# A change to a kernel

A Trainium2 kernel in raw Bass. Each change is traced through the code before it is run; then its result is given, and at the end why.

## The inputs

From the reference program:

~~~python
D_MODEL = 1024
BATCH = 1
SEQ = 256
DEPTH = 1
MEM_LEN = 256
MEM_HEADS = 4
MEM_HEAD_DIM = D_MODEL // MEM_HEADS
A_HEADS = 8
A_HEAD_DIM = 64
A_WIDTH = A_HEADS * A_HEAD_DIM
MOBA_BLOCK = 256
MOBA_TOPK = 3
B_HEADS = 4
B_QK_DIM = 64
B_V_DIM = 2 * B_QK_DIM
B_QK_WIDTH = B_HEADS * 2 * B_QK_DIM
B_WIDTH = B_HEADS * B_V_DIM
MIX_WIDTH = A_WIDTH + B_WIDTH
IN_WIDTH = 3 * A_WIDTH + 2 * B_QK_WIDTH + B_WIDTH
IN_SPLITS = [A_WIDTH, 2 * A_WIDTH, 3 * A_WIDTH, 3 * A_WIDTH + B_QK_WIDTH, 3 * A_WIDTH + 2 * B_QK_WIDTH]
N_ATT_HEADS = A_HEADS + B_HEADS
REL_BUCKETS = 32
REL_MAX_DIST = 128
D_FF = -(-8 * D_MODEL // (3 * 256)) * 256
Q_BLOCK = 128
EPS = 1e-6
NEG_INF = -1e30
DEPTH_2 = 2
HEAD_DIM = 64
ATTN_Q_HEADS = 8
ATTN_KV_HEADS = 2
ATTN_GROUP = ATTN_Q_HEADS // ATTN_KV_HEADS
WINDOW = 128
ATTN_BLOCK = 128
ROPE_THETA = 10000.0
ATTN_WIDTH = ATTN_Q_HEADS * HEAD_DIM
KV_WIDTH = ATTN_KV_HEADS * HEAD_DIM
CONV_WIDTH = D_MODEL // 2
SHORT_CONV_K = 3
GLA_HEADS = 4
def setup_inputs(seed=0):
    out = dict(first_inputs(seed))
    for name, value in second_inputs(seed + 1).items():
        if name != "x":
            out[name + "_2"] = value
    return out
def setup_inputs(seed=0):
    import zlib
    import numpy as np
    out = dict(_drawn_inputs(seed))
    spreads = {}
    factors = {'moba_out_g': 3.037,
     'diff_subln_g': 3.437,
     'cross_norm_g': 8.0,
     'mem_norm_g': 8.0,
     'ffn_norm_g': 3.022,
     'ffn_conv_b_2': 3.083,
     'ple_norm_2': 5.677,
     'hy_q_norm_2': 8.0,
     'hy_k_norm_2': 8.0,
     'gla_gate_bias_2': 2.961,
     'gla_o_norm_2': 3.019,
     'hy_sinks_2': 6.493}
    for name, (base, spread) in spreads.items():
        noise = np.random.default_rng([zlib.crc32(name.encode()), seed]).standard_normal(out[name].shape)
        drawn = base * np.exp(spread * noise) if base else spread * noise
        out[name] = __import__('jax').numpy.asarray(drawn.astype(out[name].dtype))
    for name, factor in factors.items():
        out[name] = (out[name] * factor).astype(out[name].dtype)
    return out
~~~

## The kernel

This version passes the check below. Parts that the changes do not touch are left out, as marked.

~~~python
from contextlib import ExitStack
import math
import numpy as np
import concourse.bass as bass
from concourse import mybir
F32 = mybir.dt.float32
F32R = mybir.dt.float32r
I32 = mybir.dt.int32
U8 = mybir.dt.uint8
ALU = mybir.AluOpType
ACT = mybir.ActivationFunctionType
AX_X = mybir.AxisListType.X
P = 128
T = 256
TT = T // P
DM = 1024
KT = DM // P
FF = 2816
FT = FF // P
U = 3
CHUNK = 16 * P
# ... lines 22 to 44 left out
N_CONV = 2 * 3 * 2 * FT
CONVB_COL = CONV_COL + N_CONV
N_PCOLS = CONVB_COL + 2 * 2 * FT
PHASES = [("w_in", 12, 0), ("w_ck", 4, 0), ("w_out", 4, 0), ("w_cq", 4, 0), ("w_cv", 4, 0), ("w_co", 4, 0),
# ... lines 49 to 54 stand in the diff
for _name, _k, _over_k in PHASES:
    FIRST[_name], COUNT[_name], FIRST_OUT[_name] = _c, _k, _o
    _c += _k
    _o += 0 if _over_k else _k
CHUNKS = _c
class Counts:
    def __init__(self, engine):
        self.engine, self.taken, self.sent = engine, {}, {}
        self.per_turn = {}
    def next(self, sem, events=1):
        self.taken[sem] = self.taken.get(sem, 0) + events
        return self.taken[sem]
    def one(self, sem):
        self.sent[sem] = self.sent.get(sem, 0) + 1
        return 1
    def each(self, n, body, peel=3, ahead_of_loop=None):
        def counts():
            return [(d, s, v) for d in (self.taken, self.sent) for s, v in d.items()]
        peel = min(peel, n)
        for j in range(peel):
            before = {(id(d), s): v for d, s, v in counts()}
            body(j, j % U)
        turns = (n - peel) // U
        if turns < 2:
            turns = 0
        if turns:
            start = [(d, s, v, v - before.get((id(d), s), 0)) for d, s, v in counts() if s not in self.per_turn]
            start_turn = {s: self.taken[s] for s in self.per_turn}
            if ahead_of_loop:
                ahead_of_loop()
            with self.engine.Fori(0, turns) as turn:
                for s, v in start_turn.items():
                    self.taken[s] = turn * self.per_turn[s] + v
                for u in range(U):
                    for d, s, v, step in start:
                        if step:
                            d[s] = turn * (U * step) + (v + u * step)
                    body(turn * U + (peel + u), (peel + u) % U)
            for d, s, v, step in start:
                d[s] = v + turns * U * step
            for s, v in start_turn.items():
                self.taken[s] = turns * self.per_turn[s] + v
        for j in range(peel + turns * U, n):
            body(j, j % U)
def program(nc, io, out):
    with ExitStack() as stack:
        place = {"at": (nc.sbuf_base + 31) // 32 * 32}
        def at(name, offset, shape, dtype=F32):
            return nc.alloc_sbuf_tensor_at(name, [P] + shape, dtype, offset=offset)
# ... lines 104 to 109 left out
        w_hi = sb("w_hi", [U, CHUNK], F32R)
        w_lo = sb("w_lo", [U, CHUNK], F32R)
# ... lines 112 to 115 left out
        A, B = (a_hi, a_lo), (b_hi, b_lo)
# ... lines 117 to 132 left out
        both_g = sb("both_g", [KT])
# ... lines 134 to 145 left out
        H = place["at"]
# ... lines 147 to 149 left out
        KB = 1024
# ... lines 151 to 161 left out
        bias_rows = at("bias_rows", H + 24 * KB, [N_DIST])
        onehot = at("onehot", H + 42 * KB, [N_DIST])
        table = at("table", H + 43 * KB + 512, [ATT_HEADS])
        mem_t = at("mem_t", H + 44 * KB, [KT, T])
        q_mem = at("q_mem", H + 24 * KB, [KT, T])
        C = (at("c_hi", H + 32 * KB, [KT, T], F32R), at("c_lo", H + 44 * KB, [KT, T], F32R))
        scores_mem = at("scores_mem", H + 32 * KB, [8, T])
# ... lines 169 to 174 stand in the diff
        hid = at("hid", TR + 9 * KB, [U, T])
        CONV_T = 2 + T
        conv_in = at("conv_in", TR, [U, 2, CONV_T])
        conv_out = at("conv_out", TR + 6208, [U, 2, T])
# ... lines 179 to 182 left out
        p_hi = at("p_hi", H + 46 * KB, [2, T], F32R)
        p_lo = at("p_lo", H + 48 * KB, [2, T], F32R)
# ... lines 185 to 226 left out
        G = [stack.enter_context(nc.psum_tensor(f"g{i}", [P, 512], F32)) for i in range(U)]
        D = [stack.enter_context(nc.psum_tensor(f"d{i}", [P, 512], F32)) for i in range(5)]
        STAT = 4
        bias_dram = nc.dram_tensor("bias_dram", (SKEW, ATT_HEADS * N_DIST), F32, kind="Internal").ap()
        def sem(name):
            return stack.enter_context(nc.semaphore(name))
        loaded = [sem(f"loaded{i}") for i in range(U)]
        hi_done, lo_done = sem("hi_done"), sem("lo_done")
        piece_loaded = [sem(f"piece_loaded{i}") for i in range(4)]
        piece_hi, piece_lo, got_table = sem("piece_hi"), sem("piece_lo"), sem("got_table")
        chunk_done, evicted = sem("chunk_done"), sem("evicted")
        full_dve, full_act = sem("full_dve"), sem("full_act")
        drained_dve, drained_act = sem("drained_dve"), sem("drained_act")
        x_ready, x_gated = sem("x_ready"), sem("x_gated")
# ... lines 241 to 247 left out
        hid_done, hid_hi_done, hid_split = sem("hid_done"), sem("hid_hi_done"), sem("hid_split")
# ... lines 249 to 262 left out
        act_own, dve_own, pool_own = sem("act_own"), sem("dve_own"), sem("pool_own")
        def pcol(name, i=0):
            if not isinstance(name, str):
                return name[:, i:i + 1]
            c = PCOL[name] + i
            return par[:, c:c + 1]
# ... lines 269 to 276 left out
        def tile_at(ap, j):
            return flat(ap)[:, bass.ds(j * T, T)]
        def as_tiles(ap, width=T):
            return ap.rearrange("p (f t) -> p f t", t=width)
        def pair_at(ap, j):
            return as_tiles(flat(ap)[:, bass.ds(j * 2 * T, 2 * T)])
        def right_halves(ap, n):
            return ap.rearrange("p (b x t) -> p b x t", x=2, t=n)[:, :, 1, :]
        def score_bank(b, t):
            return b if t else (STAT, 0)[b]
        def maps_of(b, t):
            return range(b % 2 + 4 * (b // 2), 4 * (b // 2) + (4 if t else 8), 2)
# ... lines 289 to 294 stand in the diff
        def piece(c, i):
            n = CHUNK // PIECES[c]
            return slice(i * n, (i + 1) * n)
        def piece_count(c, i):
# ... lines 299 to 301 left out
        def _(sp):
            count = Counts(sp)
            def load(c, slot):
                if reused(c):
                    sp.wait_ge(lo_done, c - (U - 1))
                sp.dma_start(raw[:, slot, :], io["weights"][bass.ds(c, 1)].rearrange("o p c -> p (o c)")).then_inc(loaded[slot], 16)
# ... lines 308 to 344 left out
            sp.wait_ge(evicted, FIRST_OUT["hy_in"] + 2)
# ... lines 346 to 359 left out
            stream(FIRST["gla_in"], FIRST["down2"])
            sp.dma_start(p_in[:], io["p_t"][1]).then_inc(got_p, 16)
            stream(FIRST["down2"], CHUNKS)
            parts = [slice(0, 2), slice(2, 4), slice(4, 6), slice(6, 7), slice(7, 8)]
            for i, part in enumerate(parts):
                sp.wait_ge(x_gated, len(parts) + i + 1)
                sp.dma_start(out[:, part, :], x[:, part, :]).then_inc(out_stored, 16)
            sp.wait_ge(out_stored, 16 * len(parts))
        @block.tensor
# ... lines 369 to 375 stand in the diff
            def fill(b, last, full, drained):
                if last is not None:
                    last.then_inc(full, 1)
                due[drained] = due.get(drained, 0) + 1
                free_at[b] = (drained, due[drained])
                return free_at[b]
            def mm(out, lhsT, rhs, start=True, stop=True):
                return pe.matmul(out, lhsT, rhs, start=start, stop=stop, skip_group_check=True)
            def turn(out, src, n=P):
                return pe.transpose(out, src, ident[0:n, 0:n])
            def chunk(name, j, jm, moving, fresh=False, between=None, at_k=None):
                c, n = j + FIRST[name], j + FIRST_OUT[name]
                slot, bank = (FIRST[name] + jm) % U, G[(FIRST_OUT[name] + jm) % U]
                pieces = PIECES[c] if isinstance(c, int) and c < len(PIECES) else 1
                if pieces == 1:
# ... lines 391 to 396 stand in the diff
                    elif pieces > 1 and k % (KT // pieces) == 0:
                        pe.wait_ge(piece_lo, piece_count(c, k // (KT // pieces)))
                    if k == at_k:
                        between()
                    if fresh:
                        pe.wait_ge(x_split, count.next(x_split))
                    for f in range(2):
                        cols = slice(k * 2 * P + f * P, k * 2 * P + (f + 1) * P)
                        to = bank[:, f * T:(f + 1) * T]
# ... lines 406 to 408 left out
                last.then_inc(chunk_done, 1)
            def chunk_halves(name, j, moving):
                c, n = j + FIRST[name], j + FIRST_OUT[name]
                slot = c % U
                pe.wait_ge(lo_done, c + 1)
# ... lines 414 to 424 left out
            def chunk_tokens(name, j, jm, x_parts, between=None, at_k=None):
                c, n = j + FIRST[name], j + FIRST_OUT[name]
                slot, bank = (FIRST[name] + jm) % U, G[(FIRST_OUT[name] + jm) % U]
                pe.wait_ge(lo_done, c + 1)
                pe.wait_ge(evicted, n - (U - 1))
                for k in range(KT):
                    if k == at_k:
                        between()
                    for t in range(TT):
                        to, cols = bank[:, t * 2 * P:(t + 1) * 2 * P], slice(k * 2 * P, (k + 1) * 2 * P)
                        x_hi, x_lo = (part[:, k, t * P:(t + 1) * P] for part in x_parts)
                        mm(to, x_hi, w_hi[:, slot, cols], k == 0 and t == 0, False)
                        mm(to, x_hi, w_lo[:, slot, cols], False, False)
                        last = mm(to, x_lo, w_hi[:, slot, cols], False, k == KT - 1)
                last.then_inc(chunk_done, 1)
            def turn_scale(scale, evictions):
                pe.wait_ge(evicted, evictions)
                acquire(STAT)
# ... lines 443 to 468 stand in the diff
                fill(bank, mm(D[bank][:, 0:T], ones, squares[0][:, 0:T]), full_dve, mean_done)
            def outputs(name, moving):
                def body(j, jm):
                    early = isinstance(j, int)
                    chunk(name, j, jm, moving, fresh=early and j == 0)
                    if early and j == 1:
                        norm_sum()
                count.each(COUNT[name], body)
            for j in range(W_IN_Q):
# ... lines 478 to 481 left out
                if j == 0:
# ... lines 483 to 485 left out
                    fill(0, by_distance, full_act, drained_act)
# ... lines 487 to 491 left out
            def score_tiles(q, key, q0, t):
                keys, per_bank = (t + 1) * P, 2 if t else 4
                for pair in range(0, 4 if t else 2, 2):
                    for b in (pair, pair + 1):
                        acquire(score_bank(b, t))
                    for i in range(per_bank):
                        for b in (pair, pair + 1):
                            m, bank = maps_of(b, t)[i], score_bank(b, t)
                            half = slice((m % 2) * 64, (m % 2) * 64 + 64)
                            last = mm(D[bank][:, i * keys:(i + 1) * keys], q[half, q0 + m // 2, t * P:(t + 1) * P], key(m)[half, 0:keys])
                            if i == per_bank - 1:
                                fill(bank, last, full_dve, drained_dve)
            def weigh_values(heads, values, place_of, per_bank, probs, probs_t):
                turned = {}
                for step in range(heads // 2 + 1):
                    if step < heads // 2:
                        for h in (2 * step, 2 * step + 1):
# ... lines 509 to 512 left out
                            turned[h] = fill(b, last, full_act, drained_act)
                    if step >= 1:
                        pair = (2 * step - 2, 2 * step - 1)
# ... lines 516 to 524 left out
                        if pair[1] % per_bank == per_bank - 1:
                            fill(b, last, full_act, drained_act)
# ... lines 527 to 547 left out
            pe.wait_ge(evicted, COUNT["w_in"])
# ... lines 549 to 563 left out
            for h in range(4):
                pe.wait_ge(evicted, FIRST_OUT["w_cq"] + h + 1)
# ... lines 566 to 570 left out
                fill(h, last, full_dve, drained_dve)
# ... lines 572 to 575 left out
            for step in range(5):
                if step < 4:
# ... lines 578 to 581 left out
                    turned[step] = fill(step % 2, last, full_act, drained_act)
                if step >= 1:
# ... lines 584 to 586 left out
                    pe.wait_ge(evicted, FIRST_OUT["w_cv"] + h + 1)
                    acquire(b)
                    for d in range(2):
                        to, v = D[b][:, d * T:(d + 1) * T], slice((2 * h + d) * P, (2 * h + d + 1) * P)
                        mm(to, mem_v[:, 0, v], probs_t[:, h, 0:T], True, False)
                        last = mm(to, mem_v[:, 1, v], probs_t[:, h, T:2 * T], False, True)
                    last.then_inc(full_act, 1)
                    free_at[b] = (x_split, count.taken[x_split] + 2 * (h + 1))
            for j in range(COUNT["w_co"]):
# ... lines 596 to 605 stand in the diff
                if j == 1:
                    norm_sum()
            pe.wait_ge(sq_for_pe, count.next(sq_for_pe, 3))
            acquire(0)
            fill(0, mm(D[0][:, 0:T], half_ones, hy_rot[:, 4, :]), full_dve, mean_done)
            pe.wait_ge(hy_eps_done, 1)
            acquire(3)
            for t in range(TT):
                tokens = slice(t * P, (t + 1) * P)
# ... lines 615 to 618 left out
            pe.wait_ge(evicted, FIRST_OUT["hy_in"] + 3)
# ... lines 620 to 622 left out
            hy_v_turned = fill(1, last, full_act, drained_act)
# ... lines 624 to 630 left out
            for j in (6, 7, 8):
                chunk("hy_in", j, j % U, A, between=lambda: score_tiles(hy_qk, hy_key, 0, 0), at_k=3 if j == 6 else None)
            pe.wait_ge(probs_done, count.next(probs_done))
            pe.wait_ge(*hy_v_turned)
            weigh_values(8, lambda t, h: hy_v[:, t, (h // 4) * 64:(h // 4 + 1) * 64], half_place, 4, hy_scores, hy_probs_t)
            for j in range(COUNT["hy_out"]):
# ... lines 637 to 643 stand in the diff
                    chunk(f"gate{layer}", j, j % U, moving, fresh=j == 0, between=norm_sum, at_k=4 if j == 0 else None)
                chunk_halves(f"gate{layer}", COUNT[f"gate{layer}"] - 1, moving)
            ffn(1, A)
            embedding(1, B)
            def gla_chunk(j):
                if 4 <= j < 8:
                    chunk_tokens("gla_in", j, j % U, A)
                else:
                    chunk("gla_in", j, j % U, A, fresh=j == 0, between={0: low_rank_ahead, 1: norm_sum, 9: scores_across}.get(j),
# ... lines 653 to 672 left out
            for b in (1, 2):
# ... lines 674 to 677 left out
                fill(b, last, full_dve, drained_dve)
# ... lines 679 to 681 left out
            def gla_level(i):
                if i == 0:
                    pe.wait_ge(evicted, FIRST_OUT["gla_in"] + 4)
                else:
                    pe.wait_ge(level_ready, count.next(level_ready))
                for t in range(TT):
# ... lines 688 to 696 left out
                    fill(b, last, full_dve, drained_dve)
# ... lines 698 to 704 left out
            pe.wait_ge(evicted, FIRST_OUT["gla_in"] + 8)
            pe.wait_ge(gla_scores_done, count.next(gla_scores_done))
            for b in range(4):
# ... lines 708 to 714 left out
                fill(b, last, full_act, drained_act)
# ... lines 716 to 730 left out
        def _(act):
            count = Counts(act)
            count.per_turn = {s: 16 for s in loaded}
            def fn(out, in_, func=ACT.Copy, **kw):
                return act.activation(out, in_, func, **kw)
            def split_hi(c, slot):
                if isinstance(c, int) and c >= CHUNKS:
                    return
                act.wait_ge(loaded[slot], count.next(loaded[slot], 16))
                if reused(c):
                    act.wait_ge(chunk_done, c - (U - 1))
                fn(w_hi[:, slot, :], raw[:, slot, :]).then_inc(hi_done, 1)
            def ahead(name, j, jm):
                split_hi(j + (FIRST[name] + AHEAD), (FIRST[name] + jm + AHEAD) % U)
            def out_count(name, j):
                return j + (FIRST_OUT[name] + 1)
            def loop(n, body, peel=3, function=ACT.Copy):
                count.each(n, body, peel, lambda: act.preload_act_table(function))
            def hi_parts(moving, first, src, gains=None):
                for f in range(len(src)):
                    scale = {} if gains is None else {"scale": gains[f]}
                    fn(moving[0][:, first + f, :], src[f], **scale).then_inc(x_hi_done, 1)
            def prep_pair(moving, gain, g0, src, i):
                hi_parts(moving, 2 * i, [src[:, 2 * i + f, :] for f in range(2)], [pcol(gain, g0 + 2 * i + f) for f in range(2)])
                squares(i, src)
            def squares(i, src, to=SQUARES, gain=None):
                to = to[i]
                if gain is None:
                    last = fn(to, flat(src[:, 2 * i:2 * i + 2, :]), ACT.Square)
                else:
# ... lines 761 to 770 stand in the diff
                rough_rstd()
            def rough_rstd(width=T, m=mean_sq, r=rough, preload=True, means=1):
                if preload:
                    act.preload_act_table(ACT.Abs_reciprocal_sqrt)
                act.wait_ge(mean_done, count.next(mean_done, means))
                fn(r[:, 0:width], m[:, 0:width], ACT.Abs_reciprocal_sqrt).then_inc(rough_done, 1)
# ... lines 777 to 781 left out
            def from_bank(out, in_):
                act.wait_ge(full_act, count.next(full_act))
                fn(out, in_).then_inc(drained_act, count.one(drained_act))
# ... lines 785 to 800 left out
            def square_of(att, squared):
                def after(i):
                    fn(sq[:, i, :], flat(att[:, 2 * i:2 * i + 2, :]), ACT.Square).then_inc(squared, 1)
# ... lines 804 to 812 left out
            def piece_to_hi(c, i):
# ... lines 814 to 818 left out
                fn(w_hi[:, c, piece(c, i)], raw[:, c, piece(c, i)]).then_inc(hi_done if last else piece_hi, 1)
# ... lines 820 to 831 left out
            for j in range(1, W_IN_Q):
                if j > 1:
                    ahead("w_in", j, j % U)
                if j == 1:
                    act.wait_ge(lam_dots_done, count.next(lam_dots_done))
                    fn(lam_exp[:], lam_dot[:], ACT.Exp).then_inc(lam_exp_done, 1)
# ... lines 838 to 859 left out
            act.wait_ge(chunk_done, COUNT["w_in"])
# ... lines 861 to 875 left out
            for j in range(COUNT["w_cv"]):
                ahead("w_cv", j, j % U)
            for step in range(5):
                if step < 4:
                    from_bank(probs_t[:, step, :], D[step % 2][:])
                if step >= 1:
                    h = step - 1
                    act.wait_ge(full_act, count.next(full_act))
                    hi_parts(A, 2 * h, [D[2 + h % 2][:, d * T:(d + 1) * T] for d in range(2)])
            residual("w_co", B, "ffn_norm_g")
            def hidden_hi(j, jm, ring):
                act.wait_ge(hid_done, count.next(hid_done))
                fn(tile_at(hid_hi, j), ring[:, jm % U, :]).then_inc(hid_hi_done, 1)
            def down(layer, first=0, between=None):
                name = f"down{layer}"
                def body(j, jm):
# ... lines 892 to 898 stand in the diff
                fn(cos_t[:], rope_r[:, 1, :], ACT.Sin).then_inc(rope_done, 1)
            def gated_body(j, jm):
                early = isinstance(j, int)
                if early and j == 0:
# ... lines 903 to 905 left out
                act.wait_ge(gate_done, count.next(gate_done))
                fn(gate_act[:, jm, :], gate_z[:, jm, :], ACT.Silu).then_inc(act_done, 1)
                if not isinstance(j, int) or j >= 1:
                    hidden_hi(j - 1, jm + 2, hid)
# ... lines 910 to 916 stand in the diff
                ahead("hy_in", j, j % U)
            def queries_and_keys(i):
                act.wait_ge(chunk_done, FIRST["hy_in"] + i + 1)
                bank = G[(FIRST_OUT["hy_in"] + i) % U]
                tiles = slice(2 * i, min(2 * i + 2, 5))
                fn(flat(hy_rot[:, tiles, :]), bank[:, 0:(tiles.stop - tiles.start) * T], ACT.Square).then_inc(sq_for_pe, 1)
                for f in range(tiles.start, tiles.stop):
                    gain = pcol("hy_k_norm_2" if f == 4 else "hy_q_norm_2")
                    last = fn(hy_qk[:, f, :], bank[:, (f % 2) * T:(f % 2 + 1) * T], scale=gain)
# ... lines 926 to 944 left out
            for t, cols in ((1, slice(P, 3 * P)), (0, slice(0, P))):
                act.wait_ge(max_done, count.next(max_done))
                fn(hy_sink[:, t, :], hy_sink[:, t, :], ACT.Exp).then_inc(sink_done, 1)
# ... lines 948 to 953 left out
            act.wait_ge(evicted, out_count("hy_in", 7))
# ... lines 955 to 962 left out
            def conv_ffn(layer, moving, ple_moving):
# ... lines 964 to 966 left out
                def gelu(j, jm):
                    act.wait_ge(conv_done, count.next(conv_done))
                    fn(conv_gelu[:, jm % U, :], conv_out[:, jm % U, 0, :], ACT.Gelu).then_inc(act_done, 1)
                def body(j, jm):
                    early = isinstance(j, int)
                    if early and j == 0:
                        opening(name)
                        ahead(name, 2, 2)
                    elif not early or j > 2:
                        ahead(name, j, jm)
                    act.wait_ge(evicted, out_count(name, j))
                    for f in range(2):
                        fn(conv_out[:, jm, f, :], conv_in[:, jm, f, 2:2 + T], ACT.Identity,
                           scale=column(CONV_COL, (2, 3), f, j), bias=column(CONVB_COL, (0, 1), f, j))
                    for f in range(2):
                        last = fn(conv_tap[:, jm, f, :], conv_in[:, jm, f, 0:T], scale=column(CONV_COL, (0, 3), f, j))
                    last.then_inc(tap_done, 1)
                    if not early or j >= 2:
                        hidden_hi(j - 2, jm + 1, conv_hid)
                    if not early or j >= 1:
                        gelu(j - 1, jm + 2)
                act.wait_ge(got_conv, 16)
                loop(FT, body, 4, ACT.Gelu)
                hidden_hi(FT - 2, (FT - 2) % U, conv_hid)
                ahead(f"down{layer}", 0, 0)
                gelu(FT - 1, (FT - 1) % U)
                hidden_hi(FT - 1, (FT - 1) % U, conv_hid)
# ... lines 994 to 1000 stand in the diff
                rough_rstd()
                act.preload_act_table(ACT.Sigmoid)
                for j in range(COUNT[gate] - 1):
                    act.wait_ge(evicted, out_count(gate, j))
                    fn(flat(ple_sig[:, j % 2, :, :]), flat(ple_z[:, j % 2, :, :]), ACT.Sigmoid).then_inc(act_done, 1)
                    ahead(gate, j + 1, (j + 1) % U)
                    if layer == 1 and j == 1:
                        act.wait_ge(got_gla, count.next(got_gla, 16 * 3))
                        fn(flat(gla_wlr_hi), flat(gla_wlr)).then_inc(lr_hi_done, 1)
# ... lines 1010 to 1012 left out
                for f in range(2):
# ... lines 1014 to 1017 left out
                    fn(ple_sig[:, 1, f, :], ple_z[:, 1, f, :], ACT.Sigmoid).then_inc(act_done, 1)
# ... lines 1019 to 1026 left out
            def decays(i):
                act.wait_ge(decay_done, count.next(decay_done))
                e = flat((gla_e, gla_z)[i % 2])
                fn(e, e, ACT.Exp, scale=1.0 / 16.0).then_inc(expo_done, 1)
# ... lines 1031 to 1035 left out
            fn(flat(gla_e), flat(gla_e), ACT.Exp).then_inc(act_own, count.one(act_own))
            act.wait_ge(act_own, count.sent[act_own])
            fn(flat(gla_e), flat(gla_e), ACT.Ln, bias=ones[:, 0:1]).then_inc(soft_done, 1)
# ... lines 1039 to 1051 left out
            for b in range(4):
                from_bank(flat(gla_o[:, 2 * b:2 * b + 2, :]), D[b][:])
                act.wait_ge(drained_act, count.sent[drained_act])
                fn(head_squares(b), flat(gla_o[:, 2 * b:2 * b + 2, :]), ACT.Square).then_inc(o_squared, 1)
# ... lines 1056 to 1070 left out
        def _(dve):
# ... lines 1072 to 1074 left out
            def add(out, a, b):
                return dve.tensor_tensor(out, a, b, ALU.add)
            def sub(out, a, b):
                return dve.tensor_tensor(out, a, b, ALU.subtract)
            def fused(out, a, scalar, b, op0, op1):
                return dve.scalar_tensor_tensor(out, a, scalar, b, op0, op1)
            def split_lo(c, slot):
# ... lines 1082 to 1084 left out
                sub(w_lo[:, slot, :], raw[:, slot, :], w_hi[:, slot, :].bitcast(F32)).then_inc(lo_done, 1)
            def ahead(name, j, jm):
                split_lo(j + (FIRST[name] + AHEAD), (FIRST[name] + jm + AHEAD) % U)
            def bank_of(name, j, jm):
                dve.wait_ge(chunk_done, j + (FIRST[name] + 1))
                return as_tiles(G[(FIRST_OUT[name] + jm) % U][:])
            def lo_parts(moving, first, src, gains=None):
                for f in range(len(src)):
                    dve.wait_ge(x_hi_done, count.next(x_hi_done))
                    hi, lo = moving[0][:, first + f, :].bitcast(F32), moving[1][:, first + f, :]
                    if gains is None:
                        sub(lo, src[f], hi).then_inc(x_split, 1)
                    else:
                        fused(lo, src[f], gains[f], hi, ALU.mult, ALU.subtract).then_inc(x_split, 1)
            def prep_pair(moving, gain, g0, src, i):
                lo_parts(moving, 2 * i, [src[:, 2 * i + f, :] for f in range(2)], [pcol(gain, g0 + 2 * i + f) for f in range(2)])
            def prep(moving, gain, g0=0, src=x):
                for i in range(KT // 2):
                    prep_pair(moving, gain, g0, src, i)
            def mean(bank, features, width=T, m=mean_sq):
                dve.wait_ge(full_dve, count.next(full_dve))
                dve.tensor_scalar(m[:, 0:width], D[bank][:, 0:width], 1.0 / features, EPS, ALU.mult, ALU.add).then_inc(mean_done, count.one(mean_done))
            def refine(to, width=T, m=mean_sq, r=rough, n=newton):
# ... lines 1108 to 1114 left out
                fused(to[:, 0:width], n, 1.5, r, ALU.add, ALU.mult).then_inc(dve_own, count.one(dve_own))
# ... lines 1116 to 1119 left out
            def add_squares(first, last, squares=SQUARES):
                for i in range(first, last):
                    dve.wait_ge(sq_done, count.next(sq_done))
                    if i > 1:
                        dve.wait_ge(dve_own, count.sent[dve_own])
                    if i > 0:
                        add(squares[0], squares[0], squares[i]).then_inc(dve_own, count.one(dve_own))
            def halve_squares(squares=SQUARES):
                dve.wait_ge(dve_own, count.sent[dve_own])
                add(squares[0][:, 0:T], squares[0][:, 0:T], squares[0][:, T:2 * T]).then_inc(sq_total, 1)
# ... lines 1130 to 1143 left out
            def residual(name, moving, gain, g0=0, split_first=True):
                for j in range(COUNT[name]):
                    pair = x[:, 2 * j:2 * j + 2, :]
                    add(pair, pair, bank_of(name, j, j % U)).then_inc(evicted, count.one(evicted))
# ... lines 1148 to 1154 left out
            def piece_to_lo(c, i):
# ... lines 1156 to 1161 left out
                sub(w_lo[:, c, cols], raw[:, c, cols], w_hi[:, c, cols].bitcast(F32)).then_inc(lo_done if last else piece_lo, 1)
# ... lines 1163 to 1175 left out
            def turned_scale(to):
                dve.wait_ge(full_dve, count.next(full_dve))
                dve.tensor_copy(to[:], D[STAT][:, 0:T:P]).then_inc(drained_dve, count.one(drained_dve))
# ... lines 1179 to 1186 left out
            for j in range(W_IN_Q):
                first_chunk(j)
                if j == 1:
# ... lines 1190 to 1192 left out
                    dve.tensor_reduce(lam_dot[:], lam_mul[:], AX_X, ALU.add).then_inc(lam_dots_done, 1)
                    dve.tensor_scalar(subln_g[:], pcol("diff_subln_g"), 1.0 - LAMBDA_INIT, None, ALU.mult).then_inc(dve_own, count.one(dve_own))
# ... lines 1195 to 1208 left out
            def score_tiles(s, bias, scale=QK_SCALE):
                for t, cols in ((1, TILE1), (0, TILE0)):
                    for b in range(4 if t else 2):
                        maps = maps_of(b, t)
                        dve.wait_ge(full_dve, count.next(full_dve))
                        fused(s[:, maps.start:maps.stop:2, cols], as_tiles(D[score_bank(b, t)][:], (t + 1) * P), scale,
                                        bias(maps, slice(0 if t else P, 2 * P)), ALU.mult, ALU.add).then_inc(drained_dve, count.one(drained_dve))
# ... lines 1216 to 1240 left out
            add(sq[:, 0, :], sq[:, 0, :], sq[:, 1, :]).then_inc(dve_own, count.one(dve_own))
            dve.wait_ge(dve_own, count.sent[dve_own])
            add(sq[:, 0, 0:T], sq[:, 0, 0:T], sq[:, 0, T:2 * T]).then_inc(sq_total, 1)
# ... lines 1244 to 1247 left out
            dve.wait_ge(full_dve, count.next(full_dve))
            dve.tensor_scalar(mean_sq[:, 0:T], D[1][:, 0:T], 1.0 / (4 * P), EPS, ALU.mult, ALU.add).then_inc(dve_own, count.one(dve_own))
            dve.tensor_scalar(mean_sq[:, T:2 * T], D[1][:, T:2 * T], 1.0 / DM, EPS, ALU.mult, ALU.add).then_inc(mean_done, count.one(mean_done))
            for t, cols, width in ((1, TILE1, 2 * P), (0, TILE0, P)):
# ... lines 1252 to 1257 left out
                add(scores[:, 0:4, cols], scores[:, 0::2, cols], scores[:, 1::2, cols]).then_inc(probs_done, 1)
# ... lines 1259 to 1270 left out
            for b, (m, r) in enumerate(((mean_sq, rough), (sq[:, 0, :], sq[:, 1, :]))):
                refine(m, 2 * T, m, r)
                tiles = att_b[:, 2 * b:2 * b + 2, :]
                mul(tiles, tiles, as_tiles(m[:, 0:2 * T])).then_inc(mixed_ready, count.one(mixed_ready))
# ... lines 1275 to 1285 left out
            for b in range(4):
                dve.wait_ge(full_dve, count.next(full_dve))
                dve.tensor_scalar(scores_mem[:, b:8:4, :], as_tiles(D[b][:]), 0.0625, None, ALU.mult).then_inc(drained_dve, count.one(drained_dve))
# ... lines 1289 to 1294 left out
            normalise(scores_mem, 0, slice(0, T), T).then_inc(probs_done, 1)
            for j in (1, 2, 3):
                mem_values(j)
            for h in range(4):
                dve.wait_ge(x_hi_done, count.taken[x_hi_done] + 2)
                lo_parts(A, 2 * h, [D[2 + h % 2][:, d * T:(d + 1) * T] for d in range(2)])
            residual("w_co", B, "ffn_norm_g")
            def hidden_lo(j, jm, ring):
                dve.wait_ge(hid_hi_done, count.next(hid_hi_done))
                dve.wait_ge(hid_done, count.sent[hid_done])
                sub(tile_at(hid_lo, j), ring[:, jm % U, :], tile_at(hid_hi, j).bitcast(F32)).then_inc(hid_split, 1)
            def down(layer, moving, gain, g0=0, between=None, first=0):
                name = f"down{layer}"
                def body(j, jm):
# ... lines 1309 to 1328 stand in the diff
                c1 = 6.28125
                c2 = float(np.round((two_pi - c1) * 2.0 ** 21) * 2.0 ** -21)
                c3 = two_pi - c1 - c2
                shift, r = (0.0, 0.5 * math.pi)[i], rope_r[:, i, :]
# ... lines 1333 to 1353 left out
            def gated_hid(j, jm):
                dve.wait_ge(act_done, count.next(act_done))
                dve.wait_ge(evicted, j + (FIRST_OUT["up0"] + 1))
# ... lines 1357 to 1385 left out
            dve.wait_ge(full_dve, count.next(full_dve))
            fused(hy_eps[:], D[2][:, 0:T], 64.0 * EPS / DM, hy_eps[:], ALU.mult, ALU.add).then_inc(hy_eps_done, 1)
            fused(mean_sq[:, 0:T], D[2][:, 0:T], 1.0 / DM, rstd[:], ALU.mult, ALU.mult).then_inc(dve_own, count.one(dve_own))
# ... lines 1389 to 1391 left out
            dve.tensor_scalar(mean_sq[:, 0:T], mean_sq[:, 0:T], EPS, None, ALU.add).then_inc(mean_done, count.one(mean_done))
# ... lines 1393 to 1399 left out
            mul(hy[:, 5, :], G[(FIRST_OUT["hy_in"] + 2) % U][:, T:2 * T], rstd_mem[:]).then_inc(evicted, count.one(evicted))
# ... lines 1401 to 1403 left out
            dve.wait_ge(full_dve, count.next(full_dve))
            add(hy_kmean[:], D[0][:, 0:T], hy_eps[:]).then_inc(mean_done, count.one(mean_done))
            dve.wait_ge(full_dve, count.next(full_dve))
# ... lines 1407 to 1412 left out
            add(hy_qk[:], hy_cos[:], hy_swap[:]).then_inc(dve_own, count.one(dve_own))
# ... lines 1414 to 1420 left out
            for t, cols in score_tiles(hy_scores, lambda maps, c: over(window[:, c], len(maps)), 1.0):
# ... lines 1422 to 1428 left out
                sub(hy_sink[:, t, :], sinks[:], row_max[:, t, :]).then_inc(max_done, 1)
            hy_evict(5, rstd_mem_sq)
            ahead("hy_in", 6, 0)
            for t, cols, width in ((1, TILE1, 2 * P), (0, TILE0, P)):
                dve.wait_ge(sink_done, count.next(sink_done))
                dve.wait_ge(exp_done, count.next(exp_done))
                add(row_sum[:, t, :], row_sum[:, t, :], hy_sink[:, t, :]).then_inc(dve_own, count.one(dve_own))
# ... lines 1436 to 1452 left out
            for i in range(2):
                if i == 0:
                    dve.wait_ge(conv_tapped, 1)
                for tap in range(i == 0, 3):
                    for f in (2 * i, 2 * i + 1):
# ... lines 1458 to 1461 left out
                        else:
                            fused(hy_conv[:, f, :], src, w, hy_conv[:, f, :], ALU.mult, ALU.add).then_inc(dve_own, count.one(dve_own))
# ... lines 1464 to 1477 left out
            def conv_ffn(layer, ple_moving):
# ... lines 1479 to 1481 left out
                def taps(j, jm):
                    m = jm % U
                    dve.wait_ge(tap_done, count.next(tap_done))
                    dve.wait_ge(evicted, j + (FIRST_OUT[name] + 1))
                    for f in range(2):
                        o = conv_out[:, m, f, :]
                        fused(o, conv_in[:, m, f, 1:1 + T], tap_column(1, f, j), o, ALU.mult, ALU.add).then_inc(dve_own, count.one(dve_own))
                    dve.wait_ge(dve_own, count.sent[dve_own])
                    add(conv_out[:, m, :, :], conv_out[:, m, :, :], conv_tap[:, m, :, :]).then_inc(conv_done, 1)
# ... lines 1491 to 1493 left out
                def body(j, jm):
                    early = isinstance(j, int)
                    if early and j == 0:
                        opening(name)
                    mul(conv_in[:, jm, :, 2:2 + T], bank_of(name, j, jm), over(rstd[:], 2)).then_inc(evicted, count.one(evicted))
                    if not early or j >= 2:
                        conv_hidden(j - 2, jm + 1)
                    if not early or j >= 3:
                        hidden_lo(j - 3, jm, conv_hid)
                    if not early or j >= 1:
                        taps(j - 1, jm + 2)
                    if early and j == 0:
                        ahead(name, 2, 2)
                    elif not early or j > 2:
                        ahead(name, j, jm)
# ... lines 1509 to 1520 left out
                sub(flat(p_lo), flat(p_in), flat(p_hi).bitcast(F32)).then_inc(p_split, 1)
# ... lines 1522 to 1524 left out
                def finish(j):
                    dve.wait_ge(act_done, count.next(act_done))
                    m, pair = ple_mul[:, j % 2, :, :], x[:, 2 * j:2 * j + 2, :]
                    mul(m, ple_sig[:, j % 2, :, :], as_tiles(D[j][:])).then_inc(drained_dve, count.one(drained_dve))
# ... lines 1529 to 1541 left out
                def half_evict(f):
# ... lines 1543 to 1546 left out
                    bank = (G[(FIRST_OUT[gate] + 3) % U], D[STAT])[f]
# ... lines 1548 to 1714 left out
        def _(pool):
# ... lines 1716 to 1790 left out
~~~

## The check

Each version is built for the chip and then run in the instruction-level simulator with its race detector on. The run must end, and the outputs must be finite and agree with the reference within bounds. A version can fail by a data race, a semaphore race, a deadlock, NaN or inf, wrong values, a read of memory that it has not written, or a refusal by the build. The simulator fills memory that was never written with NaN and refuses most reads of bytes that still belong to an earlier tile.

## Change 1, to the kernel above

~~~diff
--- before.py
+++ after.py
@@ -49,6 +49,7 @@
           ("up0", FT, 0), ("down0", FT // 2, 1), ("hy_in", 9, 0), ("hy_out", 4, 0), ("up1", FT, 0),
           ("down1", FT // 2, 1), ("proj1", 1, 1), ("gate1", 4, 0), ("gla_in", 12, 0), ("gla_out", 4, 0),
           ("up2", FT, 0), ("down2", FT // 2, 1), ("proj2", 1, 1), ("gate2", 4, 0)]
+AFTER_DOWN = {"down0": "hy_in", "down1": "gate1", "down2": "gate2"}
 W_IN_Q = 6
 FIRST, COUNT, FIRST_OUT = {}, {}, {}
 _c = _o = 0
@@ -169,6 +170,7 @@
         hid_hi = at("hid_hi", H, [FT, T], F32R)
         gain_sq = at("gain_sq", H + 26 * KB, [4, 2 * T])
         hid_lo = at("hid_lo", H + 22 * KB, [FT, T], F32R)
+        hid_both = at("hid_both", H, [2, FT * T], F32R)
         gate_z = at("gate_z", TR, [U, T])
         up_z = at("up_z", TR + 3 * KB, [U, T])
         gate_act = at("gate_act", TR + 6 * KB, [U, T])
@@ -289,6 +291,12 @@
         restart = flat(gla_w[0])
         def head_squares(b):
             return sq[:, b, :] if b < 2 else flat(gla_w[1])[:, (b - 2) * 2 * T:(b - 1) * 2 * T]
+        def down_place(name, f):
+            bank = (STAT, 0, 1, 2, 3)[f - 3:f - 2] if name == "down0" and f >= 3 else (0, 1, 2, 3, STAT)[f:f + 1] if name != "down0" else ()
+            if bank:
+                return D[bank[0]], bank[0], None
+            ring = (FIRST_OUT[AFTER_DOWN[name]] + (f if name == "down0" else f - 5)) % U
+            return G[ring], None, ring
         TURN_BANKS = (0, 1, STAT)
         SQUARES = [sq_sum[:], sq[:, 0, :], sq[:, 1, :], newton[:]]
         GAIN_SQUARES = [gain_sq[:, i, :] for i in range(KT // 2)]
@@ -369,7 +377,7 @@
         def _(pe):
             count = Counts(pe)
             due = {}
-            free_at = {}
+            free_at, ring_free_at = {}, {}
             def acquire(b):
                 if b in free_at:
                     pe.wait_ge(*free_at[b])
@@ -391,6 +399,9 @@
                     pe.wait_ge(lo_done, c + 1)
                 if reused(n):
                     pe.wait_ge(evicted, n - (U - 1))
+                ring = (FIRST_OUT[name] + jm) % U
+                if ring in ring_free_at:
+                    pe.wait_ge(x_ready, ring_free_at.pop(ring))
                 for k in range(KT):
                     if pieces > 1 and k == KT - KT // pieces:
                         pe.wait_ge(lo_done, c + 1)
@@ -443,26 +454,61 @@
                 for t in range(TT):
                     last = turn(D[STAT][:, t * P:(t + 1) * P], scale[:, t * P:(t + 1) * P])
                 fill(STAT, last, full_dve, drained_dve)
-            def chunk_k(name, j, jm, moving, k0):
+            def project(name, moving):
+                c = FIRST[name]
+                pe.wait_ge(lo_done, c + 1)
+                for h in range(2):
+                    for f in range(KT):
+                        if h == 0 and f % 2 == 0:
+                            acquire(f // 2)
+                        to = D[f // 2][:, (f % 2) * T:(f % 2 + 1) * T]
+                        cols = slice(h * DM + f * P, h * DM + (f + 1) * P)
+                        mm(to, w_hi[:, c % U, cols], moving[0][:, h, :], h == 0 and f % 2 == 0, False)
+                        mm(to, w_hi[:, c % U, cols], moving[1][:, h, :], False, False)
+                        last = mm(to, w_lo[:, c % U, cols], moving[0][:, h, :], False, h == 1)
+                last.then_inc(chunk_done, 1)
+            def down_pass(name, c, slot, h, f, tile, first, final):
+                to = down_place(name, f)[0]
+                cols = slice(h * DM + f * P, h * DM + (f + 1) * P)
+                at_tile = bass.ds(tile * T, T)
+                mm(as_tiles(to[:]), w_hi[:, slot, cols], hid_both[:, :, at_tile], first, False)
+                return mm(to[:, 0:T], w_lo[:, slot, cols], hid_both[:, 0, at_tile], False, final)
+            def down_chunk(name, j, jm):
                 c, slot = j + FIRST[name], (FIRST[name] + jm) % U
-                first = isinstance(j, int) and j == 0
-                final = isinstance(j, int) and j == COUNT[name] - 1
+                opened = isinstance(j, int) and j == 0
+                pe.wait_ge(hid_split, count.next(hid_split, 2))
                 pe.wait_ge(lo_done, c + 1)
-                order = [(h, f) for f in range(KT) for h in range(2)] if final else [(h, f) for h in range(2) for f in range(KT)]
-                for h, f in order:
-                    if first and h == 0 and f % 2 == 0:
-                        acquire(f // 2)
-                    to = D[f // 2][:, (f % 2) * T:(f % 2 + 1) * T]
-                    cols = slice(h * DM + f * P, h * DM + (f + 1) * P)
-                    m_hi, m_lo = (tile_at(m, k0 + h) for m in moving)
-                    mm(to, w_hi[:, slot, cols], m_hi, first and h == 0 and f % 2 == 0, False)
-                    mm(to, w_hi[:, slot, cols], m_lo, False, False)
-                    last = mm(to, w_lo[:, slot, cols], m_hi, False, final and h == 1)
-                    if final and h == 1 and f in (1, 3, 5) and name[:4] == "down":
-                        fill(f // 2, last, full_dve, x_ready)
+                last_up = FIRST_OUT[AFTER_DOWN[name]]
+                for h in range(2):
+                    for i in range(KT):
+                        f = (i + (3 if name == "down0" else 0)) % KT
+                        if opened and h == 0:
+                            bank = down_place(name, f)[1]
+                            if bank is None:
+                                pe.wait_ge(evicted, last_up - U + (i - 5) + 1)
+                            else:
+                                acquire(bank)
+                        last = down_pass(name, c, slot, h, f, j * 2 + h, opened and h == 0, False)
                 last.then_inc(chunk_done, 1)
-                if final and name[:4] == "down":
-                    fill(3, None, None, x_ready)
+            def down_end(name):
+                n = COUNT[name]
+                pe.wait_ge(hid_split, count.next(hid_split, 4))
+                pe.wait_ge(lo_done, FIRST[name] + n)
+                for f in range(KT):
+                    for j in (n - 2, n - 1):
+                        c = FIRST[name] + j
+                        for h in range(2):
+                            last = down_pass(name, c, c % U, h, f, j * 2 + h, False, j == n - 1 and h == 1)
+                    if f < KT - 1:
+                        last.then_inc(full_dve, 1)
+                    else:
+                        last.then_inc(chunk_done, 2)
+                    due[x_ready] = due.get(x_ready, 0) + 1
+                    _, bank, ring = down_place(name, f)
+                    if bank is None:
+                        ring_free_at[ring] = due[x_ready]
+                    else:
+                        free_at[bank] = (x_ready, due[x_ready])
             def norm_sum(squares=SQUARES, bank=STAT):
                 pe.wait_ge(sq_total, count.next(sq_total))
                 acquire(bank)
@@ -596,10 +642,9 @@
                 chunk("w_co", j, j % U, A, fresh=j == 0)
             def ffn(layer, moving):
                 outputs(f"up{layer}", moving)
-                def body(j, jm):
-                    pe.wait_ge(hid_split, count.next(hid_split, 2))
-                    chunk_k(f"down{layer}", j, jm, (hid_hi, hid_lo), j * 2)
-                count.each(COUNT[f"down{layer}"], body)
+                name = f"down{layer}"
+                count.each(COUNT[name] - 2, lambda j, jm: down_chunk(name, j, jm))
+                down_end(name)
             ffn(0, B)
             for j in range(4):
                 chunk("hy_in", j, j % U, A, fresh=j == 0, between=lambda: norm_sum(GAIN_SQUARES, 2), at_k=3 if j == 2 else None)
@@ -637,7 +682,7 @@
                 chunk("hy_out", j, j % U, B, fresh=j == 0)
             def embedding(layer, moving):
                 pe.wait_ge(p_split, count.next(p_split))
-                chunk_k(f"proj{layer}", 0, 0, (p_hi, p_lo), 0)
+                project(f"proj{layer}", (p_hi, p_lo))
                 for b in range(4):
                     fill(b, None, None, drained_dve)
                 for j in range(COUNT[f"gate{layer}"] - 1):
@@ -761,10 +806,13 @@
                     for f in range(2):
                         last = fn(to[:, f * T:(f + 1) * T], src[:, 2 * i + f, :], ACT.Square, scale=pcol(gain, 2 * i + f))
                 last.then_inc(sq_done, 1)
-            def prep(ready, moving, gain, g0=0):
+            def after_down(name, moving, gain, g0=0):
                 for i in range(KT // 2):
-                    act.wait_ge(ready, count.next(ready))
-                    prep_pair(moving, gain, g0, x, i)
+                    act.wait_ge(x_ready, count.next(x_ready, 2))
+                    hi_parts(moving, 2 * i, [x[:, 2 * i + f, :] for f in range(2)], [pcol(gain, g0 + 2 * i + f) for f in range(2)])
+                    if i == KT // 2 - 1:
+                        ahead(name, COUNT[name] - 1, (COUNT[name] - 1) % U)
+                    squares(i, x)
             def opening(name):
                 ahead(name, 0, 0)
                 ahead(name, 1, 1)
@@ -892,7 +940,7 @@
                     ahead(name, j + first, jm + first)
                     if between and isinstance(j, int) and j == 2:
                         between()
-                loop(COUNT[name] - first, body)
+                loop(COUNT[name] - first - 1, body)
             def rope_tables():
                 act.wait_ge(angles_done, 1)
                 fn(sin_t[:], rope_r[:, 0, :], ACT.Sin)
@@ -910,7 +958,7 @@
             loop(FT, gated_body, 3, ACT.Silu)
             hidden_hi(FT - 1, (FT - 1) % U, hid)
             down(0, between=rope_tables)
-            prep(x_ready, A, both_g)
+            after_down("down0", A, both_g)
             for i in range(KT // 2):
                 squares(i, x, GAIN_SQUARES, "final_norm_g")
             def hy_ahead(j):
@@ -994,7 +1042,7 @@
                 act.wait_ge(got_p, count.next(got_p, 16))
                 fn(flat(p_hi), flat(p_in)).then_inc(p_hi_done, 1)
                 down(layer, 1)
-                prep(x_ready, ple_moving, "ple_norm_2", (layer - 1) * KT)
+                after_down(f"down{layer}", ple_moving, "ple_norm_2", (layer - 1) * KT)
                 ahead(f"proj{layer}", 0, 0)
                 gate = f"gate{layer}"
                 ahead(gate, 0, 0)
@@ -1309,20 +1357,25 @@
                     ahead(name, j + first, jm + first)
                     if between and isinstance(j, int) and j < 2:
                         between(j)
-                count.each(COUNT[name] - first - 1, body)
-                for b in range(4):
-                    if b < 3:
+                count.each(COUNT[name] - first - 2, body)
+                for f in range(KT):
+                    if f < KT - 1:
                         dve.wait_ge(full_dve, count.next(full_dve))
                     else:
                         dve.wait_ge(chunk_done, FIRST[name] + COUNT[name])
-                    pair = x[:, 2 * b:2 * b + 2, :]
-                    add(pair, pair, as_tiles(D[b][:])).then_inc(x_ready, count.one(x_ready))
-                    if b > 0:
-                        prep_pair(moving, gain, g0, x, b - 1)
+                    tile, bank = x[:, f, :], down_place(name, f)[0]
+                    add(tile, tile, bank[:, T:2 * T]).then_inc(dve_own, count.one(dve_own))
+                    dve.wait_ge(dve_own, count.sent[dve_own])
+                    add(tile, tile, bank[:, 0:T]).then_inc(x_ready, count.one(x_ready))
+                    if f % 2 == 1 and f > 1:
+                        prep_pair(moving, gain, g0, x, f // 2 - 1)
+                    if f == 3:
+                        ahead(name, COUNT[name] - 2, (COUNT[name] - 2) % U)
                 dve.wait_ge(x_ready, count.sent[x_ready])
                 prep_pair(moving, gain, g0, x, 3)
+                add_squares(0, KT // 2 - 1)
                 ahead(name, COUNT[name] - 1, (COUNT[name] - 1) % U)
-                add_squares(0, KT // 2)
+                add_squares(KT // 2 - 1, KT // 2)
                 halve_squares()
             def rope_angles(i):
                 two_pi, magic = 2.0 * math.pi, 1.5 * 2.0 ** 23
~~~

### Trace

1. Hunks in order.
- `AFTER_DOWN`: names the phase whose ring of G banks follows each down projection.
- `hid_both`: new SBUF name at H, `[2, FT*T]` F32R.
- `down_place`: maps output tile f to a D bank or a G ring bank.
- `ring_free_at`: new dictionary in PE, and a wait on `x_ready` in `chunk`.
- `chunk_k` is split into `project`, `down_pass`, `down_chunk` and `down_end`. Touches D[0..4], G[0..2], `hid_split`, `lo_done`, `evicted`, `full_dve`, `chunk_done`, `x_ready`.
- `ffn` runs COUNT-2 chunks, then `down_end`; `embedding` calls `project`.
- ACT: `prep` becomes `after_down` (two `x_ready` per pair); the last `ahead` moves into it; the loop is one shorter.
- DVE: the loop is one shorter again, eight tiles with two adds each, `ahead` for COUNT-2 at f == 3, COUNT-1 after three squares.

2. Does `hid_both` cover the right bytes? One row is FT*T*4 = 22*256*4 = 22528 bytes = 22 KB. `hid_hi` is at H, `hid_lo` at `H + 22 * KB`. So `hid_both[:, 0]` is `hid_hi` and `hid_both[:, 1]` is `hid_lo`, with the same dtype. The name itself is never written; the bytes are written by ACT (`fn(tile_at(hid_hi, j)...)`) and DVE (`sub(tile_at(hid_lo, j)...).then_inc(hid_split, 1)`). The DVE write waits on `hid_hi_done`, so `hid_split` covers both halves. By address this is initialised. Whether the builder tracks F32R producers by name is not shown.

3. Is the wide matmul legal? Moving `hid_both[:, :, at_tile]` is [128, 2, 256] = 512 columns, the output `as_tiles(to[:])` is 512 fp32 = one bank. The Trainium skill's tensor engine page gives 128x512 as the moving maximum for all dtypes. The step of 5632 elements stays within one partition row and within 16 bits. Legal.

4. Arithmetic. `w_hi` times both halves puts hi*hi in columns 0:256 and hi*lo in 256:512; `w_lo` times hi adds to 0:256. DVE adds `bank[:, T:2 * T]` and then `bank[:, 0:T]` to the tile. These are the same three products as before. `first` is set only on the 512-wide matmul of j=0, h=0. The PSUM page says first clears the bits of the whole bank, and nothing else is in that bank now, so later matmuls accumulate. The upper half never carries stop; that page says last has no observable effect and allows a synchronised read of a partial sum.

5. Places. `down0`: f=3..7 give slices [0:1]..[4:5] of (STAT,0,1,2,3); f=0,1,2 give an empty slice (the condition selects `()`), so rings (FIRST_OUT["hy_in"]+0,1,2)%3. Others: f=0..4 give D 0,1,2,3,STAT; f=5,6,7 give rings FIRST_OUT[gate]+0,1,2. Eight distinct banks each time.

6. Are the banks free at opening? D banks go through `acquire(bank)`. For G the wait is `last_up - U + (i - 5) + 1`. In `down0` i=5 is f=0; in the others i=5 is f=5; both name ring last_up+0, last used by output last_up-3, whose eviction brings the count to last_up-2 = last_up-3+0+1. i=7: last_up, the last up output evicted. `proj` does not count outputs, so FIRST_OUT["gate1"] equals the outputs before `down1`. Closed by the wait line.

7. PE trips. n = COUNT-2 = 9, peel 3, two turns of three, none left. `hid_split` steps by 2: 18, then `count.next(hid_split, 4)` gives 22 = FT. Tiles: j=0 reads 0,1; j=8 reads 16,17; `down_end` j=9,10 reads 18..21. `opened` is true only in the peeled j=0.

8. Could withholding the last two `chunk_done` stall the splits? Chunk c needs `chunk_done` c-2. Chunk FIRST+10 needs FIRST+8, reached inside the nine. `down_end` waits for `lo_done` FIRST+11. DVE's loop reaches `ahead` index COUNT-3 = 8 (n is 9 with first 0; 8 with first 1, where one turn is too few and the body is unrolled). AHEAD's value is left out. With 2, index 8 splits FIRST+10, which suffices; with 3, index 7 does, and index 8 splits FIRST+11, needing FIRST+9, the ninth chunk. Either way PE starts `down_end`, and it has no further wait inside.

9. ACT's loop ends at index COUNT-2: needs FIRST+9 (AHEAD 2) or FIRST+10 (AHEAD 3). The latter arrives with `last.then_inc(chunk_done, 2)`, and PE needs nothing from ACT to get there. DVE's `ahead` at f == 3 needs that `hi_done`, already queued before `after_down`. No cycle.

10. Slots: `down_end` reads chunks 9 and 10 until f=7. Their slots are overwritten only after `chunk_done` FIRST+10 or more, which arrives with the last matmul. Matmuls complete in program order by the tensor engine page, so all reads are over. An increment of 2 departs from the skill's overview, which states compute semaphores by 1; the printed code shows no refusal of it. A residual build risk.

11. DVE tail. PE sends `full_dve` for f=0..6 (7), DVE takes 7 and uses `chunk_done` FIRST+11 for f=7. The two adds on one tile are read-after-write on one engine; closed by `dve.wait_ge(dve_own, count.sent[dve_own])`. Then `x_ready` reaches 8 per down, and PE's `due` counts 8.

12. ACT/DVE exchange. ACT waits 2, 4, 6, 8 beyond its base. DVE at f=3 prepares pair 0 after its x_ready 4, needing `x_hi_done` of pair 0, which ACT gives after x_ready 2. f=5 pair 1, f=7 pair 2, then pair 3. DVE's reads of x are ordered after its adds through ACT's `x_ready` wait. `add_squares(0, 3)` needs ACT's squares 0..2, issued before pair 3's hi parts; then `ahead` COUNT-1 matches ACT's, issued before squares(3); then the fourth. Orders agree, so `loaded` counts keep slot order.

13. Release of banks. `hy_in` chunks 0..2 pop rings waiting x_ready 1..3; gate chunks 0..2 go through `chunk` (only the fourth is `chunk_halves`) and pop 6..8. `project` acquires D 0..3 with x_ready 1..4, all sent by DVE before its f == 3 prep. `norm_sum` acquires STAT or bank 2. Proj's own weight, FIRST+11, is split at f == 3 at the latest, independent of PE's next phase. No cycle.

14. `gain_sq` (H+26..34 KB) overlaps `hid_lo`. ACT writes it after `after_down`, hence after all eight `x_ready`, the last of which follows `chunk_done` from the last matmul. Closed. `p_hi` at H+46 KB lies past `hid_both`'s 44 KB.

15. Weighing. The riskiest new accesses are the G banks borrowed by down. They are opened by `evicted` and returned by `pe.wait_ge(x_ready, ring_free_at.pop(ring))`. The remaining doubts are the build's view of `hid_both` and the increment of 2; left-out lines might hold another waiter on `x_ready`. No fault follows from the printed lines, so a pass is forecast.

Verdict before the run: it passes the check (chance of passing: 82 in 100).

### Result

The version read memory that it had not written, or went out of bounds.

~~~text
RuntimeError: Attempt to read data for sbuf tensor hid_both_103 (id: 60) accessed memory that's potentially conflicting with
  - hid_hi_100 (line 104, 
~~~

## Trying a fix

The message refuses a read through `hid_both` (its label is `hid_both_103`, id 60) because `hid_hi_100` holds potentially conflicting bytes; it is cut after "line 104". Change 1 set this off by allocating `hid_both` at H beside `hid_hi` at H and `hid_lo` at H + 22 KB. One row is 22 * 256 * 4 = 22528 bytes, so the addresses match exactly. ACT and DVE write through the two old tensors, while `down_pass` reads through the third, which nothing writes. Waits cannot transfer that ownership. A repair needs one tensor for writers and readers, with `hid_hi` and `hid_lo` as views of its rows. Mending the allocation keeps the 512-column matmul; the narrow matmul's `hid_both[:, 0, at_tile]` had the same slip and is mended with it.

~~~diff
--- before.py
+++ after.py
@@ -168,8 +168,7 @@
         C = (at("c_hi", H + 32 * KB, [KT, T], F32R), at("c_lo", H + 44 * KB, [KT, T], F32R))
         scores_mem = at("scores_mem", H + 32 * KB, [8, T])
-        hid_hi = at("hid_hi", H, [FT, T], F32R)
+        hid_both = at("hid_both", H, [2, FT * T], F32R)
+        hid_hi, hid_lo = (hid_both[:, h, :].rearrange("p (f t) -> p f t", t=T) for h in range(2))
         gain_sq = at("gain_sq", H + 26 * KB, [4, 2 * T])
-        hid_lo = at("hid_lo", H + 22 * KB, [FT, T], F32R)
-        hid_both = at("hid_both", H, [2, FT * T], F32R)
         gate_z = at("gate_z", TR, [U, T])
         up_z = at("up_z", TR + 3 * KB, [U, T])
~~~

Writers and both matmul reads now use one tensor over the same 44 KB, and the views keep the shape `[P, FT, T]` that `tile_at` flattens. No address, count or wait changes. The risks are a left-out `flat` or other use that needs a tensor instead of a view, a detector that treats the two-row read as one long range, and a later fault in the bank handover that the first error hid. The printed orders there hold, so a pass is likelier. Chance of passing: 77 in 100.

The patched version passed the check.

The pass confirms that allocating `hid_both` once, with `hid_hi` and `hid_lo` as views of its rows, satisfies the ownership check; the patched version was not run on a chip. The patch only quiets the check: bytes, instructions and waits are those of the failing version. It gives up nothing of the change, neither the 512-column matmul nor any overlap. The left-out `flat` accepted the views, which the forecast had named as a risk.

## Why change 1 failed

The deciding rule stands in the description of the check: most reads are refused while their bytes still belong to another tile, here one under a different name at the same address. Before the change, `tile_at(m, k0 + h)` read each half through the tensor that ACT or DVE had written, so names and bytes agreed.

By the code, PE waits on `hid_split`, which DVE raises after waiting on `hid_hi_done`, so these operands would be in place on a chip too: only the checker objects to this read (not run on a chip).

The trace in hindsight. Step 2 went wrong. It noted "The name itself is never written" and then settled on "By address this is initialised". That assumed ownership follows addresses; the remaining doubt was put on whether the builder tracks producers, and step 15 repeated it as "the build's view of `hid_both`". Its sentence "No fault follows from the printed lines" was therefore false as well. The statement of the check, that the simulator "refuses most reads of bytes that still belong to an earlier tile", was not applied. Set beside the new allocation and the unchanged writes in `hidden_hi` and `hidden_lo`, it decides the case before the run.

The step's arithmetic is right, and so is its ordering through `hid_split`; neither answers the ownership question. The doubt of step 10 about `last.then_inc(chunk_done, 2)` was no fault in this check: the patched version keeps that line and passed. That pass does not settle the chip.

To carry over. When a change reads SBUF bytes through a second tensor allocated over them, check that the writes of those bytes go through that same tensor or through views of it; equal addresses and a correct semaphore do not satisfy this simulator's ownership check.
